# A change to a kernel

A Trainium2 kernel in raw Bass. Each change is traced through the code before it is run; then its result is given, and at the end why.

## The inputs

From the reference program:

~~~python
D_MODEL = 2048
BATCH = 1
SEQ = 256
DEPTH = 1
CHUNK = 64
N_MIXERS = 4
CONV_KERNEL = 31
LN_EPS = 1e-5
RWKV_HEAD_DIM = 64
RWKV_HEADS = D_MODEL // RWKV_HEAD_DIM
DECAY_LORA = 96
AAA_LORA = 96
GATE_LORA = 256
GN_EPS = 64e-5
SHORT_KERNEL = 3
FOX_HEAD_DIM = 128
FOX_HEADS = D_MODEL // FOX_HEAD_DIM
Q_BLOCK = 128
D_FF = 4 * D_MODEL
RMS_EPS = 1e-6
D_MIX = D_MODEL
D_POOL = D_MIX // 2
POOL_WINDOWS = (2, 4, 8, 16)
N_POOL_GROUPS = len(POOL_WINDOWS)
POOL_GROUP = D_POOL // N_POOL_GROUPS
D_ATTN = D_MIX - D_POOL
N_HEADS = 8
HEAD_DIM = D_ATTN // N_HEADS
IDX_HEADS = 16
IDX_DIM = 64
INDEXER_SCALE = (IDX_HEADS * IDX_DIM) ** -0.5
MAX_TOPK = 256
N_BUCKETS = 32
MAX_DISTANCE = 128
PEER_HEADS = 8
PEER_KEYS = 128
N_EXPERTS = PEER_KEYS * PEER_KEYS
PEER_QDIM = 256
PEER_HALF = PEER_QDIM // 2
PEER_TOPK = 16
PEER_CHUNK = 128
ALPHA = (2 * DEPTH) ** 0.25
BETA = (8 * DEPTH) ** -0.25
NEG_INF = -1e30
D_IN = sum(SPLIT_SIZES)
_drawn_inputs = setup_inputs
def setup_inputs(seed=0):
    out = dict(first_inputs(seed))
    for name, value in second_inputs(seed + 1).items():
        if name != "x":
            out[name + "_2"] = value
    return out
def setup_inputs(seed=0):
    import zlib
    import numpy as np
    out = dict(_drawn_inputs(seed))
    spreads = {}
    factors = {'norm1_g': 3.041,
     'cc_b_in': 3.117,
     'cc_ln_g': 2.944,
     'cc_ln_b': 3.298,
     'ln2_b_2': 2.79,
     'norm2_g': 3.358,
     'cc_dw_b': 3.354,
     'cc_b_out': 3.996}
    for name, (base, spread) in spreads.items():
        noise = np.random.default_rng([zlib.crc32(name.encode()), seed]).standard_normal(out[name].shape)
        drawn = base * np.exp(spread * noise) if base else spread * noise
        out[name] = __import__('jax').numpy.asarray(drawn.astype(out[name].dtype))
    for name, factor in factors.items():
        out[name] = (out[name] * factor).astype(out[name].dtype)
    return out
~~~

## The kernel

This version passes the check below. Parts that the changes do not touch are left out, as marked.

~~~python
from contextlib import ExitStack
import concourse.bass as bass
from concourse import mybir
F32 = mybir.dt.float32
F32R = mybir.dt.float32r
U32 = mybir.dt.uint32
ACT = mybir.ActivationFunctionType
ALU = mybir.AluOpType
AX = mybir.AxisListType.X
P = 128
TOK = 256
NT = TOK // P
D = 2048
KT = D // P
# ... lines 15 to 54 left out
TO_MEAN = -KT / SHIFT_TILES
CHUNKS = ((0, 2), (2, 4), (4, 8), (8, 12), (12, 16))
# ... lines 57 to 62 left out
def build(nc, a, out):
    with ExitStack() as ctx:
# ... lines 65 to 74 left out
        X = at("X", o_x, [P, KT, TOK])
        T = at("T", o_t, [P, KT, TOK])
        fold = T[:, KT - 4:KT]
        A = at("A", o_ah, [P, 2, KT, TOK], F32R)
        assert o_al == o_ah + KT * TOK * 4
        A_hi, A_lo = A[:, 0], A[:, 1]
# ... lines 81 to 85 left out
        VT = at("VT", o, [P, V_END]); o += V_END * 4
        dwT = at("dwT", o, [P, KT, 32]); o += KT * 32 * 4
# ... lines 88 to 103 left out
        Z = at("Z", o_z, [P, KT, TOK])
        B = at("B", o_z + 16 * KB, [P, 2, KT, TOK], F32R)
# ... lines 106 to 111 left out
        tile_sum = at("tile_sum", o_z + 56 * KB, [P, TOK])
        rstd2 = at("rstd2", o_z + 57 * KB, [P, TOK])
        xsq = at("xsq", o_z + 58 * KB, [P, 4, TOK])
        proj = at("proj", o_z, [P, 40, TOK])
        wt = at("wt", o_z + 48 * KB, [P, KT, 144])
# ... lines 117 to 131 left out
        qh = at("qh", o_z, [P, KT, TOK])
        hnat = at("hnat", o_z + 16 * KB, [P, NT, D])
        s_sc = (at("s_sc0", o_z + 32 * KB, [P, KT, KEYS]), at("s_sc1", o_z + 40 * KB, [P, KT, KEYS]))
# ... lines 135 to 178 left out
        rows_raw = at("rows_raw", o_raw, [P, RING // 2, D])
        def row(t, j):
            if j < RING // 2:
                return rows_split[:, j, :]
            return (rows_raw if t else rows_act)[:, j - RING // 2, :]
        part_row = {**{f"s{j}": rows_split[:, j, :] for j in range(4)}, **{f"r{j}": rows_raw[:, j, :] for j in range(4)},
                    "x1": at("row_x1", o_z + 40 * KB, [P, D])[:], "x2": at("row_x2", o_z + 56 * KB, [P, D])[:],
                    "x3": at("row_x3", o_z + 16 * KB, [P, D])[:], "x4": at("row_x4", o_z + 24 * KB, [P, D])[:]}
        def last_use(name):
            return TOK // 2 + HALF + max(n for n, used in enumerate(PART_ROWS) if used == name)
        wmat = at("wmat", base, [P, NT * PARTS, KEYS, PART])
        hot = at("hot", o_z, [P, 2, 2, 4, KEYS])
        v_bytes = DENSE * 4
        v_hi = (at("v_hi0", o_z + 34 * KB + V_SLOTS * v_bytes, [P, DENSE], F32R), at("v_hi1", o_z, [P, DENSE], F32R))
        g_lo = at("g_lo", o_z + v_bytes, [P, 2, NT, P], F32R)
        assert v_bytes + 2 * KB <= 8 * KB
        rest = at("rest", o_z + 8 * KB, [P, NT, REST])
        g_hi = at("g_hi", o_z + 8 * KB + NT * REST * 4, [P, 2, NT, P], F32R)
        assert 8 * KB + NT * REST * 4 + 2 * KB <= 16 * KB - 1536
        vrows = at("vrows", o_z + 16 * KB, [P, RING, REST])
        assert RING * REST * 4 <= 18 * KB
        v_raw = at("v_raw", o_z + 34 * KB, [P, V_SLOTS, DENSE])
        v_lo = at("v_lo", o_z + 34 * KB, [P, V_SLOTS, DENSE], F32R)
        assert 34 * KB + (V_SLOTS + 1) * v_bytes <= 64 * KB
        gb = (at("gain", base, [P, D]), at("shift2", base + 16 * KB, [P, D]))
        y = at("y", base + 48 * KB, [P, NT, D])
        def psum(name):
# ... lines 206 to 211 stand in the diff
            return [sem(n) for n in names]
        raw_in = sems(*[f"raw_in{c}" for c in range(4)])
        hi_done, lo_done = sems("hi_done", "lo_done")
        sub_used = sem("sub_used")
        bank_done = sems(*[f"bank_done{m}" for m in range(4)])
        bank_free = sems(*[f"bank_free{m}" for m in range(4)])
        passed = sem("passed")
        consts_in, cst2_in, rows_in = sems("consts_in", "cst2_in", "rows_in")
        part_in = sems(*[f"part_in{c}" for c in range(4)])
        xsq_ok, xsc_ok = sems("xsq_ok", "xsc_ok")
        xadd_ok, ssq_ok, sum_ok, proj_ok = sems("xadd_ok", "ssq_ok", "sum_ok", "proj_ok")
        vt_ps, vt_ok, x_ps, x_ok = sems("vt_ps", "vt_ok", "x_ps", "x_ok")
        rbB_ok, brow_ps, brow_ok, brow_out = sems("rbB_ok", "brow_ps", "brow_ok", "brow_out")
        conv_step, dve_step, diag_ok, taps_ps = sems("conv_step", "dve_step", "diag_ok", "taps_ps")
        rsq_ok, hidh_ok, hid_ok = sems("rsq_ok", "hidh_ok", "hid_ok")
        NORMS = ("rms1", "lnc", "rms2", "rms3", "ln1")
        n_mean, n_meansb, n_cent, n_sq, n_var, n_eps, n_root, n_out, n_hi, n_op = (
            {n: sem(f"{n}_{what}") for n in NORMS if n[0] == "l" or what in ("out", "hi", "op")
             or n != "rms1" and what in ("mean", "sq", "eps", "root")}
            for what in ("mean", "meansb", "cent", "sq", "var", "eps", "root", "out", "hi", "op"))
        silu_ok, warm_xeps_ok = sems("silu_ok", "warm_xeps_ok")
        fold_ok, relu_ok = sems("fold_ok", "relu_ok")
        wt_in, wt2_ok, poolw_in, BT_in, tail_ps, tail_ok = sems("wt_in", "wt2_ok", "poolw_in", "BT_in", "tail_ps", "tail_ok")
        pooled_ok, pool_ps, pm_ok, pm_hi, mix_op = sems("pooled_ok", "pool_ps", "pm_ok", "pm_hi", "mix_op")
        idx_ps, idx_rel, idx_acc = sems("idx_ps", "idx_rel", "idx_acc")
        v_ps, v_ok, lg_ps, lg_ok, cen_ok, exp_ok, prob_ok = sems(
# ... lines 238 to 248 left out
        half_ok, half_ps = n_hi["ln1"], n_op["ln1"]
# ... lines 250 to 275 left out
        def _(sp):
# ... lines 277 to 314 left out
            for g in range(1, 4):
                G = G_QRY + g
# ... lines 317 to 344 left out
        def _(pool):
            def low_weights(first, end):
                with pool.Fori(first, end) as G:
                    for s in range(SUBS):
                        pool.wait_ge(hi_done, G * SUBS + (s + 1))
                        nc.gpsimd.tensor_tensor(w_lo[:, s % 4], raw[:, s // 2, 2 * (s % 2):2 * (s % 2) + 2, :],
                                                w_hi[:, s % 4].bitcast(F32), ALU.subtract).then_inc(lo_done, 1)
            def centred_and_summed():
# ... lines 353 to 359 left out
                for n, (first, end, other) in enumerate(((0, 4, 4), (0, 4, 8), (0, 2, 2), (0, 1, 1))):
                    pool.wait_ge(n_sq["lnc"], min(n + 2, 3))
                    pool.wait_ge(n_cent["lnc"], 4 + n)
                    nc.gpsimd.tensor_tensor(T[:, first:end, :], T[:, first:end, :], T[:, other:other + end - first, :], ALU.add
# ... lines 364 to 429 left out
        def _(pe):
            def group(hi, lo, G, ready, base, step, order, hooks, both=None):
                for s in range(SUBS):
# ... lines 433 to 436 left out
                    for m in range(4):
                        if s == 0:
                            pe.wait_ge(bank_free[m], G + 1)
                        for k in range(2):
# ... lines 441 to 443 left out
                            if both is not None:
                                nc.tensor.matmul(bank[m][:].rearrange("p (s t) -> p s t", s=2), wh, both[:, :, kt, :],
                                                 start=(kt == 0), stop=False)
                                last = nc.tensor.matmul(bank[m][:, TOK:2 * TOK], wl, hi[:, kt, :], start=False,
                                                        stop=(kt == KT - 1))
# ... lines 449 to 451 left out
                            last = nc.tensor.matmul(dst, wl, hi[:, kt, :], start=False, stop=(kt == KT - 1))
# ... lines 453 to 461 left out
            def mean_of_sum(ready, value, done):
                pe.wait_ge(ready, value)
                nc.tensor.matmul(misc[0][:, 0:TOK], ones, tile_sum[:], start=True, stop=True).then_inc(done, 1)
# ... lines 465 to 471 left out
            def turn_taps():
                pe.wait_ge(rows_in, 32)
                pe.wait_ge(n_out["rms1"], KT)
# ... lines 475 to 484 left out
            for r in range(KT // 2):
# ... lines 486 to 490 left out
            for r in range(KT // 2):
# ... lines 492 to 500 left out
            groups(A_hi, A_lo, G_IN, 1, n_op["rms1"], order=swap, hooks={6: turn_taps})
            pe.wait_ge(vt_ok, 2)
            pe.wait_ge(n_out["rms1"], KT)
# ... lines 504 to 525 left out
            with pe.Fori(1, 7) as g:
                group(A_hi, A_lo, g, n_op["rms1"], 0, 1, swap, {1: lambda: taps(g - 1)})
            group(A_hi, A_lo, 7, n_op["rms1"], 0, 1, swap, {1: lambda: taps(6), 2: first_tiles})
# ... lines 529 to 538 left out
            for k in (12, 13):
                add_to(bank[1], T, k, start=k == 12)
            pe.wait_ge(n_cent["lnc"], 8)
            add_to(bank[1], T, 0)
# ... lines 543 to 547 left out
            for k in (14, 15):
                last = add_to(bank[1], T, k, stop=k == 15)
            last.then_inc(n_var["lnc"], 1)
            groups(B_hi, B_lo, G_OUT, 4, n_op["lnc"], both=B)
            groups(A_hi, A_lo, G_MLP, 4, n_op["rms2"], step=2, both=A)
            mean_of_sum(ssq_ok, KT, n_mean["rms2"])
            groups(B_hi, B_lo, G_MLP + 4, 4, hid_ok, step=2, both=B)
            with pe.Fori(1, 4) as q:
                groups(A_hi, A_lo, q * 8 + G_MLP, 4, n_op["rms2"], step=2, both=A)
                groups(B_hi, B_lo, q * 8 + (G_MLP + 4), 4, hid_ok, base=q * KT, step=2, both=B)
            def project(i, hooks={}):
                groups(A_hi, A_lo, G_PROJ + i, 1, n_op["rms3"], step=2, hooks=hooks)
# ... lines 560 to 570 left out
            project(0, {7: lambda: mean_of_sum(ssq_ok, 2 * KT, n_mean["rms3"])})
            project(1)
            def tail_columns():
                pe.wait_ge(wt2_ok, 1)
                pe.wait_ge(n_out["rms3"], 2 * KT)
                for k in range(KT):
                    nc.tensor.matmul(misc[0][:, 0:TOK], wt[:, k, 0:P], X[:, k, :], start=(k == 0), stop=(k == KT - 1))
                for t in range(NT):
                    for k in range(KT):
                        last = nc.tensor.matmul(misc[1][:, t * 16:t * 16 + 16], X[:, k, t * P:(t + 1) * P],
                                                wt[:, k, P:P + 16], start=(k == 0), stop=(k == KT - 1))
# ... lines 582 to 661 left out
            groups(A_hi, A_lo, G_MIX, 3, mix_op, both=A)
            groups(A_hi, A_lo, G_MIX + 3, 1, mix_op, hooks={2: first_sum}, both=A)
            def rest_sum(m):
                pe.wait_ge(bank_free[m], G_QRY + 1)
                return nc.tensor.matmul(misc[2][:, 0:TOK], ones, X[:, SHIFT_TILES + m, :], start=(m == 0), stop=(m == 3))
            def rest_squares(m):
                pe.wait_ge(n_sq["ln1"], 3 + m + 1)
                return nc.tensor.matmul(misc[1][:, 0:TOK], ones, T[:, SHIFT_TILES + m, :], start=False, stop=(m == 3))
            pe.wait_ge(sum_ok, SHIFT_TILES + 1)
            for k in range(2):
                nc.tensor.matmul(misc[1][:, 0:TOK], ones, T[:, k, :], start=(k == 0), stop=False)
# ... lines 673 to 684 left out
            def tokens_turned(first):
                for r in range(first, first + 4):
                    if r >= 4:
                        pe.wait_ge(hn_ok, r - 3)
                    for i in range(4):
                        t, k = r // 4, 4 * (r % 4) + i
                        last = nc.tensor.transpose(misc[r % 4][:, i * P:(i + 1) * P], X[:, k, t * P:(t + 1) * P], ident)
# ... lines 692 to 715 left out
            def first_queries(*tiles):
                for m in tiles:
                    pe.wait_ge(bank_free[m], G_QRY + 1)
                for k in range(KT):
                    pe.wait_ge(n_out["ln1"], 2 * (k // 2) + 2)
                    pe.wait_ge(raw_in[k // 4], (G_QRY + 9) * 16)
                    for m in tiles:
                        last = nc.tensor.matmul(bank[m][:, 0:TOK], raw[:, k // 4, k % 4, m * P:(m + 1) * P], X[:, k, :],
                                                start=(k == 0), stop=(k == KT - 1))
                        if m == 3 and k % 2 and k < KT - 1:
                            last.then_inc(sub_used, 1)
                        if k == KT - 1:
                            last.then_inc(bank_done[m], 1)
            def queries(G, hooks):
                for s in range(SUBS):
# ... lines 731 to 734 left out
                    for m in range(4):
                        if s == 0:
                            pe.wait_ge(bank_free[m], G + 1)
                        for k in range(2):
                            kt = 2 * s + k
                            last = nc.tensor.matmul(bank[m][:, 0:TOK],
                                                    raw[:, s // 2, 2 * (s % 2) + k, m * P:(m + 1) * P],
                                                    X[:, kt, :], start=(kt == 0), stop=(kt == KT - 1))
# ... lines 743 to 859 left out
        def _(act):
            def round_sub(G, s, raw_count):
                act.wait_ge(raw_in[s // 2], raw_count)
                if s >= 4:
                    act.wait_ge(sub_used, G * 7 + (s - 3))
                elif s == 3:
                    if not (isinstance(G, int) and G == 0):
                        act.wait_ge(bank_done[3], G)
                elif not (isinstance(G, int) and G == 0):
                    act.wait_ge(sub_used, G * 7 + (s - 2))
                nc.scalar.copy(w_hi[:, s % 4], raw[:, s // 2, 2 * (s % 2):2 * (s % 2) + 2, :]).then_inc(hi_done, 1)
            def ahead(G, now, then, last=False, middle=None, first=3):
                for s in range(first, SUBS):
                    round_sub(G, s, now)
                if middle:
                    middle()
                if not last:
                    for s in range(3):
                        round_sub(G + 1, s, then)
            def landed(G):
                return (G + 9) * 16
            def squares(n, src, first, end):
                nc.scalar.activation(T[:, first:end, :], src[:, first:end, :], ACT.Square).then_inc(n_sq[n], 1)
            def first_mean(n, ps, out):
                act.wait_ge(n_mean[n], 1)
                nc.scalar.mul(out, ps, TO_MEAN).then_inc(n_meansb[n], 1)
            def rest_of_mean(n, ps, pair):
                act.wait_ge(n_mean[n], 2)
                nc.scalar.mul(pair[:, 0, :], ps, -1.0).then_inc(n_meansb[n], 1)
                nc.scalar.activation(pair[:, 1, :], ps, ACT.Square).then_inc(n_meansb[n], 1)
            def take_root(n):
                act.wait_ge(n_eps[n], 1)
                nc.scalar.activation(root[:], rstd[:], ACT.Sqrt).then_inc(n_root[n], 1)
            def rms_tiles(n, g, base):
# ... lines 894 to 900 stand in the diff
            VEC = (("norm1_g", V_N1), ("norm2_g", V_N2), ("final_g", V_FIN), ("cc_b_in", V_BV), ("cc_dw_b", V_DWB),
                   ("cc_ln_g", V_LNG), ("cc_ln_b", V_LNB), ("cc_b_out", V_BOUT), ("ln1_g", V_L1G),
                   ("ln1_b", V_L1B), ("pool_scale", V_PSC))
            for name, col in VEC:
                v = a[name].rearrange("(r c) -> r c", c=P) if name == "final_g" else a[name][0].rearrange("(r c) -> r c", c=P)
                act.dma_start(vrow[col % P:col % P + v.shape[0], col // P, :], v).then_inc(
                    consts_in, 16)
            act.dma_start(rb[:], a["rel_bias"]).then_inc(rows_in, 16)
            act.dma_start(dwn[0:4 * TAPS, :], a["cc_dw"][0].rearrange("j (c n) -> (j c) n", c=4)).then_inc(rows_in, 16)
            def load_table(function, n):
                nc.scalar.activation(warm[:, n:n + 1], warm[:, 7:8], function)
            act.wait_ge(warm_xeps_ok, 1)
            load_table(ACT.Sqrt, 0)
            for c in range(4):
                act.wait_ge(part_in[c], 16)
                nc.scalar.activation(T[:, 2 * c:2 * c + 2, :], xnat[:, 0, 512 * c:512 * c + 512].rearrange("p (k n) -> p k n", k=2),
                                     ACT.Square, accum_out=xstat[:, 0, c:c + 1]).then_inc(xsq_ok, 1)
            act.wait_ge(warm_xeps_ok, 2)
            nc.scalar.activation(xstat[:, :, 6], xstat[:, :, 5], ACT.Sqrt).then_inc(xsq_ok, 1)
            for r in range(8):
                if r == 3:
                    act.wait_ge(vt_ps, 1)
                    nc.scalar.copy(VT[:], bank[0][:, 0:V_END]).then_inc(vt_ok, 1)
                act.wait_ge(x_ps, r + 1)
                nc.scalar.copy(X[:, 2 * r:2 * r + 2, :], x_banks[r][:].rearrange("p (k t) -> p k t", k=2)).then_inc(x_ok, 1)
            for s in range(2):
                round_sub(0, s, 32)
            for r in range(8):
                if r == 2:
                    round_sub(0, 2, 32)
                act.wait_ge(n_out["rms1"], 2 * r + 2)
                nc.scalar.copy(A_hi[:, 2 * r:2 * r + 2, :], T[:, 2 * r:2 * r + 2, :]).then_inc(n_hi["rms1"], 1)
# ... lines 933 to 938 left out
            def sigmoids(g):
                for i in range(2):
# ... lines 941 to 943 left out
                    nc.scalar.activation(sig[:, i, :], bank[i][:, 0:TOK], ACT.Sigmoid,
                                         bias=VT[:, bass.ds(V_BG + i + 2 * g, 1)]).then_inc(bank_free[i], 1)
            def gates(g):
                sigmoids(g)
                if not (isinstance(g, int) and g == 0):
                    act.wait_ge(taps_ps, 2 * g)
                    act.sem_inc(passed, 1)
                tap_diagonals(g, range(PE_TAPS))
            def taps_in():
                act.wait_ge(vt_ps, 2)
                nc.scalar.copy(dwT[:, :, 0:TAPS].rearrange("p (c b) j -> p b c j", c=4),
                               misc[3][:, 0:16 * TAPS].rearrange("p (b j c) -> p b c j", b=4, c=4)).then_inc(vt_ok, 1)
            ahead(0, 32, 64, middle=taps_in)
            act.wait_ge(vt_ok, 2)
            gates(0)
            for h in range(HEADS):
                act.wait_ge(brow_ps, h + 1)
                nc.scalar.copy(brow[:, h, :], misc[h % 4][:, 0:384]).then_inc(brow_ok, 1)
            act.wait_ge(brow_ok, HEADS)
            act.dma_start(scratch.rearrange("(h p x) -> p h x", p=P, x=384), brow[:]).then_inc(brow_out, 16)
            with act.Fori(1, 7) as g:
                ahead(g, (g + 1) * 32, (g + 2) * 32)
                gates(g)
            for s in range(3, SUBS):
                round_sub(7, s, 8 * 32)
                if s == 3:
                    act.wait_ge(taps_ps, 14)
                tap_diagonals(7, range(LAST_TAPS)[(s - 3) * LAST_TAPS // 5:(s - 2) * LAST_TAPS // 5])
                if s == 5:
                    first_mean("lnc", misc[2][:, TOK:2 * TOK], mean_sb[:])
# ... lines 974 to 979 stand in the diff
                squares("lnc", Z, 4 * p, 4 * p + 4)
            act.wait_ge(n_cent["lnc"], 4)
            squares("lnc", Z, 12, 14)
            act.wait_ge(conv_step, 7 * CONV_STEPS + LAST_STEPS)
            squares("lnc", Z, 14, 16)
            rest_of_mean("lnc", bank[0][:, 0:TOK], sig)
# ... lines 986 to 991 stand in the diff
                                         scale=VT[:, V_LNG + k:V_LNG + k + 1]).then_inc(silu_ok, 1)
                act.wait_ge(silu_ok, end)
                nc.scalar.copy(B_hi[:, first:end, :], T[:, first:end, :]).then_inc(n_hi["lnc"], 1)
            MORE = 7
            def four_more(G):
                for s in range(3, MORE):
# ... lines 998 to 1004 stand in the diff
                for m in range(4):
                    act.wait_ge(bank_done[m], G + 1)
                    act.sem_inc(passed, 1)
                    nc.scalar.copy(fold[:, m, :], bank[m][:, TOK:2 * TOK]).then_inc(fold_ok, 1)
            def mlp_in(q):
                for g in range(4):
                    G = q * 8 + (G_MLP + g)
                    ahead(G, landed(G), landed(G + 1), first=MORE if isinstance(q, int) and q == 0 and g == 0 else 3)
                    fold_banks(G)
                    for m in range(4):
                        act.wait_ge(bank_free[m], G + 2)
                        nc.scalar.activation(relu[:, m, :], sq[:, m, :], ACT.Relu).then_inc(relu_ok, 1)
                    for m in range(4):
                        act.wait_ge(relu_ok, q * 16 + (4 * g + m + 1))
                        nc.scalar.activation(B_hi[:, 4 * g + m, :], relu[:, m, :], ACT.Square).then_inc(hidh_ok, 1)
                    act.wait_ge(hidh_ok, q * 16 + (4 * g + 4))
            def mlp_out(q):
                with act.Fori(0, 4) as g:
                    G = q * 8 + g + (G_MLP + 4)
                    ahead(G, landed(G), landed(G + 1))
                    fold_banks(G)
            mlp_in(0)
            take_root("rms2")
            mlp_out(0)
            with act.Fori(1, 3) as q:
                mlp_in(q)
                mlp_out(q)
            mlp_in(3)
            for g in range(4):
                G = G_MLP + 28 + g
                ahead(G, landed(G), landed(G + 1), first=MORE if g else 3)
                fold_banks(G)
                four_more(G + 1)
                rms_tiles("rms3", g, KT)
            def small_weights():
                take_root("rms3")
                act.wait_ge(n_op["rms3"], KT)
# ... lines 1042 to 1052 left out
            def keys_twice():
                act.wait_ge(wt_in, 64)
                nc.scalar.copy(wt[:, :, 0:64], wt[:, :, 64:128]).then_inc(wt2_ok, 1)
            def tail():
                act.wait_ge(tail_ps, 1)
                act.wait_ge(n_op["rms3"], KT)
                nc.scalar.copy(kidx[:], misc[0][:, 0:TOK]).then_inc(tail_ok, 1)
# ... lines 1060 to 1067 left out
            def pool_scaled():
                for g in range(4):
                    act.wait_ge(pool_ps, g + 1)
                    for o in range(2):
                        nc.scalar.mul(proj[:, 2 * g + o, :], misc[g][:, o * TOK:(o + 1) * TOK],
                                      VT[:, V_PSC + 2 * g + o:V_PSC + 2 * g + o + 1]).then_inc(pm_ok, 1)
# ... lines 1074 to 1076 left out
            def values(i):
                for kb in range(NT):
                    act.wait_ge(v_ps, 2 * i + kb + 1)
                    nc.scalar.copy(vnat[:, kb, 512 * i:512 * i + 512], misc[2 + kb][:]).then_inc(v_ok, 1)
            def turned(b, before):
                for r in range(2 * (b + 1)):
                    act.wait_ge(pT_ps, before + r + 1)
                    nc.scalar.copy(pT[b][:, 4 * r:4 * r + 4, :], misc[r][:].rearrange("p (i q) -> p i q", i=4)
# ... lines 1085 to 1091 left out
            for i in range(10):
                G = G_PROJ + i
                ahead(G, landed(G), landed(G + 1), middle=middles.get(i), first=3 if i else MORE)
# ... lines 1095 to 1098 left out
            for p in range(2):
                act.wait_ge(pm_ok, 4 * p + 4)
                nc.scalar.copy(A_hi[:, 4 * p:4 * p + 4, :], proj[:, 4 * p:4 * p + 4, :]).then_inc(pm_hi, 1)
            values(1)
            for n, (b, i) in enumerate(((1, 0), (0, 0), (1, 1), (0, 1))):
                act.wait_ge(att_ps, n + 1)
                nc.scalar.copy(A_hi[:, 8 + 4 * i:12 + 4 * i, b * P:(b + 1) * P],
                               misc[n][:].rearrange("p (i q) -> p i q", i=4)).then_inc(att_hi, 1)
            load_table(ACT.Sqrt, 3)
            with act.Fori(G_MIX, G_QRY - 1) as G:
                ahead(G, landed(G), landed(G + 1))
            act.dma_start(subk[:], a["peer_subkeys"][0].rearrange("i k d -> k i d")).then_inc(subk_in, 16)
            for s in range(3, SUBS):
                round_sub(G_QRY - 1, s, landed(G_QRY - 1))
                if s == 4:
                    first_mean("ln1", misc[0][:, 0:TOK], misc[0][:, TOK:2 * TOK])
                if s > 4:
                    act.wait_ge(n_cent["ln1"], s - 4)
                    squares("ln1", X, 4 * (s - 5), 4 * (s - 4))
            for m in range(4):
                act.wait_ge(bank_free[m], G_QRY + 1)
                squares("ln1", X, SHIFT_TILES + m, SHIFT_TILES + m + 1)
            rest_of_mean("ln1", misc[2][:, 0:TOK], shift)
            take_root("ln1")
            def query_out(g, m):
                act.wait_ge(bank_done[m], G_QRY + g + 1)
                nc.scalar.copy(qh[:, 4 * g + m, :], bank[m][:, 0:TOK]).then_inc(bank_free[m], 1)
            def scores(src, t, first, n):
                nc.scalar.copy(s_sc[t][:, first:first + n, :], src[:, 0:n * P].rearrange("p (i k) -> p i k", i=n)
# ... lines 1128 to 1136 left out
            def tokens_out(first):
                for r in range(first, first + 4):
                    act.wait_ge(hn_ps, r + 1)
                    nc.scalar.copy(hnat[:, r // 4, 512 * (r % 4):512 * (r % 4) + 512], misc[r % 4][:]).then_inc(hn_ok, 1)
# ... lines 1141 to 1143 left out
            nc.scalar.copy(subT[:], misc[3][:, 0:2 * P].rearrange("p (i k) -> p i k", i=2)).then_inc(subT_ok, 1)
# ... lines 1145 to 1173 left out
            def weights_out(t, q, r, h):
                act.wait_ge(quad_ps, 2 * r + (h + 8 * q + 32 * t + 3))
                act.sem_inc(passed, 1)
                nc.scalar.copy(wmat[:, t * PARTS + q, :, bass.ds(8 * r + 4 * h, 4)].rearrange("p i n -> p n i"),
# ... lines 1178 to 1191 left out
            def part_coefT(q):
                act.wait_ge(coefT_ps, 2 + q)
                nc.scalar.copy(coefT[:, 1, q * PART:(q + 1) * PART], misc[2][:, 0:PART]).then_inc(coefT_ok, 1)
            def part_tokens_out(q):
                for c in range(4):
                    act.wait_ge(hn_ps, 8 + 4 * q + c + 1)
                    nc.scalar.copy(hpart[q % 2][:, 512 * c:512 * c + 512], (bank[2], misc[1])[c % 2][:]).then_inc(hn_ok, 1)
            def keys_out(t):
                act.wait_ge(keyT_ps, t + 1)
                nc.scalar.mul(neg_key[:], misc[t][:, 0:2 * P].rearrange("p (s n) -> p s n", s=2), -1.0).then_inc(key_neg_ok, 1)
                if t:
                    nc.scalar.copy(keyT[:], misc[t][:, 0:2 * P].rearrange("p (s n) -> p s n", s=2)).then_inc(keyT_ok, 1)
# ... lines 1204 to 1207 left out
            def value_high(R, u, cols):
# ... lines 1209 to 1211 left out
                nc.scalar.copy(v_hi[u % 2][:, cols], v_raw[:, u, cols]).then_inc(vhi_ok, 1)
            def weights_high(R, u):
                act.wait_ge(piece_used, 12 * R + (3 * u + 3))
                nc.scalar.copy(g_hi[:, u % 2].rearrange("p t (q n) -> p (t q) n", q=PARTS),
                               wmat[:, :, bass.ds(4 * R + u, 1), :].rearrange("p t o n -> p t (o n)")).then_inc(ghi_ok, 1)
            act.wait_ge(eid_ok, CHOSEN.index((0, 3)) + 1)
            nc.scalar.copy(pick[:].rearrange("p q (b n) -> p q b n", b=PARTS), ident.rearrange("p (q n) -> p q n", q=PARTS)
# ... lines 1219 to 1224 left out
            nc.scalar.copy(coefT[:, 0, :], misc[2][:, 0:P]).then_inc(coefT_ok, 1)
# ... lines 1226 to 1267 left out
            nc.scalar.copy(coef[:, 1, :], misc[3][:, 0:P]).then_inc(coefT_ok, 1)
# ... lines 1269 to 1278 left out
        def _(dve):
# ... lines 1280 to 1283 left out
            def normalise(n, src, sums, pair, scaled, low):
                def less_rest(c):
                    first, end = CHUNKS[c]
                    tiles = src[:, first:end, :]
                    step(V.tensor_tensor(tiles, tiles, over_tiles(pair[:, 0, :], end - first), ALU.add))
                dve.wait_ge(n_meansb[n], 3)
                less_rest(0)
                dve.wait_ge(n_var[n], 1)
                V.scalar_tensor_tensor(rstd[:], sums[:, 0:TOK], LN_EPS, pair[:, 1, :], ALU.add, ALU.subtract
                                       ).then_inc(n_eps[n], 1)
                less_rest(1)
                dve.wait_ge(n_root[n], 1)
                step(V.reciprocal(rstd[:], root[:]))
                scaled(0)
                scaled(1)
                for c in range(2, len(CHUNKS)):
                    less_rest(c)
                    low(c - 2)
                    scaled(c)
                for c in range(len(CHUNKS) - 2, len(CHUNKS)):
                    low(c)
            def reciprocal_root(n, ps, eps, done):
                dve.wait_ge(done, 1)
                V.tensor_scalar(rstd[:], ps[:, 0:TOK], eps, None, ALU.add).then_inc(n_eps[n], 1)
                dve.wait_ge(n_root[n], 1)
                step(V.reciprocal(rstd[:], root[:]))
            def low_part(n, c, src, hi, lo):
                first, end = CHUNKS[c]
                dve.wait_ge(n_hi[n], c + 1)
                V.tensor_tensor(lo[:, first:end, :], src[:, first:end, :], hi[:, first:end, :].bitcast(F32), ALU.subtract
                                ).then_inc(n_op[n], (end - first) // 2)
# ... lines 1315 to 1333 stand in the diff
            step(V.memset(upad[:, :, 0:PAD], 0.0), hold=False)
            for c in range(4):
                dve.wait_ge(part_in[c], 16)
                x1 = xnat[:, 1, 512 * c:512 * c + 512]
                V.tensor_tensor_reduce(out=T[:, 8 + 2 * c:10 + 2 * c, :].rearrange("p k n -> p (k n)"), in0=x1, in1=x1, scale=1.0,
                                       scalar=0.0, op0=ALU.mult, op1=ALU.add, accum_out=xstat[:, 1, c:c + 1]
                                       ).then_inc(xsq_ok, 1)
            dve.wait_ge(xsq_ok, 4 * NT)
            step(V.tensor_reduce(xstat[:, :, 4], xstat[:, :, 0:4], AX, ALU.add))
            V.tensor_scalar(xstat[:, :, 5], xstat[:, :, 4], 1.0 / D, RMS_EPS, ALU.mult, ALU.add).then_inc(warm_xeps_ok, 1)
            dve.wait_ge(xsq_ok, 4 * NT + 1)
            step(V.reciprocal(xstat[:, :, 7], xstat[:, :, 6]))
            for half in range(2):
                cols = slice(half * D // 2, (half + 1) * D // 2)
                for t in range(NT):
                    V.tensor_scalar(xsc[:, t, cols], xnat[:, t, cols], xstat[:, t, 7:8], None, ALU.mult).then_inc(xsc_ok, 1)
            dve.wait_ge(vt_ok, 1)
            def low_pair(r):
                dve.wait_ge(n_hi["rms1"], r + 1)
                V.tensor_tensor(A_lo[:, 2 * r:2 * r + 2, :], T[:, 2 * r:2 * r + 2, :],
                                A_hi[:, 2 * r:2 * r + 2, :].bitcast(F32), ALU.subtract).then_inc(n_op["rms1"], 1)
            for r in range(8):
                dve.wait_ge(x_ps, r + 9)
                for i in range(2):
                    k = 2 * r + i
                    V.tensor_scalar(T[:, k, :], misc[r % 4][:, i * TOK:(i + 1) * TOK], VT[:, V_N1 + k:V_N1 + k + 1],
                                    None, ALU.mult).then_inc(n_out["rms1"], 1)
# ... lines 1361 to 1371 left out
            def convolve(g, first, steps, mean_out=False):
                for i in range(2):
                    dve.wait_ge(bank_done[2 + i], g + 1)
                    dve.wait_ge(bank_free[i], g + 2)
                    V.scalar_tensor_tensor(upad[:, i, PAD:PAD + TOK], bank[2 + i][:, 0:TOK],
                                           VT[:, bass.ds(V_BV + i + 2 * g, 1)], sig[:, i, :], ALU.add, ALU.mult
                                           ).then_inc(bank_free[2 + i], 1)
                for n in range(steps):
# ... lines 1380 to 1382 left out
                    if n < 2:
                        dve.wait_ge(bank_free[2 + i], g + 2)
                        V.tensor_scalar(partial, upad[:, i, j:j + TOK], tap(g, i, j),
                                        VT[:, bass.ds(V_DWB + i + 2 * g, 1)], ALU.mult, ALU.add
# ... lines 1387 to 1392 left out
                    elif j < TAPS:
                        V.scalar_tensor_tensor(z if j == TAPS - 1 else partial, upad[:, i, j:j + TOK], tap(g, i, j),
                                               partial, ALU.mult, ALU.add).then_inc(conv_step, 1)
# ... lines 1396 to 1407 left out
            def conv_scaled(c):
                first, end = CHUNKS[c]
                V.tensor_tensor(Z[:, first:end, :], Z[:, first:end, :], over_tiles(rstd[:], end - first),
                                ALU.mult).then_inc(n_out["lnc"], 1)
            dve.wait_ge(brow_out, 16)
            normalise("lnc", Z, bank[1], sig, conv_scaled, lambda c: low_part("lnc", c, T, B_hi, B_lo))
            for g in range(4):
                for m in range(4):
                    k = 4 * g + m
                    dve.wait_ge(bank_done[m], G_OUT + g + 1)
                    step(V.tensor_tensor(X[:, k, :], bank[m][:, TOK:2 * TOK], X[:, k, :], ALU.add))
                    V.scalar_tensor_tensor(X[:, k, :], bank[m][:, 0:TOK], VT[:, V_BOUT + k:V_BOUT + k + 1], X[:, k, :],
# ... lines 1420 to 1427 left out
            def mlp_in(q):
                for g in range(4):
                    G = q * 8 + (G_MLP + g)
                    folded(q, G, g, 0)
                    for m in range(4):
                        dve.wait_ge(relu_ok, q * 16 + (4 * g + m + 1))
                        V.tensor_tensor(sq[:, m, :], relu[:, m, :], relu[:, m, :], ALU.mult).then_inc(rsq_ok, 1)
                    for m in range(4):
                        dve.wait_ge(rsq_ok, q * 16 + (4 * g + m + 5))
                        dve.wait_ge(hidh_ok, q * 16 + (4 * g + m + 1))
                        V.tensor_tensor(B_lo[:, 4 * g + m, :], sq[:, m, :], B_hi[:, 4 * g + m, :].bitcast(F32),
                                        ALU.subtract).then_inc(hid_ok, 1)
                    dve.wait_ge(hid_ok, q * 16 + (4 * g + 4))
            def mlp_out(q, last=False):
                for g in range(4):
                    G = q * 8 + (G_MLP + 4 + g)
                    folded(q, G, g, 1)
                    for m in range(4):
                        dve.wait_ge(bank_free[m], G + 2)
                        step(V.tensor_tensor(sq[:, m, :], sq[:, m, :], rstd2[:], ALU.mult), hold=False)
                    for m in range(4):
                        dve.wait_ge(dve_step, step.count - 3 + m)
                        V.tensor_tensor(X[:, 4 * g + m, :], sq[:, m, :], X[:, 4 * g + m, :], ALU.add
                                        ).then_inc(xadd_ok, 1)
                    dve.wait_ge(xadd_ok, q * 16 + (4 * g + 4))
                    if last:
                        rms_tiles("rms3", g, V_FIN, KT)
            mlp_in(0)
            reciprocal_root("rms2", misc[0], RMS_EPS, n_mean["rms2"])
            step(V.tensor_tensor(rstd2[:], rstd[:], rstd[:], ALU.mult))
# ... lines 1458 to 1461 left out
            def read_out(i):
                G, first = G_PROJ + i, 4 * PROJ_ORDER[i]
                for m in range(4):
                    dve.wait_ge(bank_done[m], G + 1)
                    V.tensor_tensor(proj[:, first + m, :], bank[m][:, 0:TOK], rstd[:], ALU.mult
# ... lines 1467 to 1470 left out
            def accumulate(b, heads, fill, before=0):
                nk = P * (b + 1)
                per = 512 // nk
                for i, h in enumerate(heads):
# ... lines 1475 to 1478 left out
                    V.scalar_tensor_tensor(score[:, 0:nk], misc[n % 4][:, (i % per) * nk:(i % per + 1) * nk],
                                           widx[:, b, h:h + 1], score[:, 0:nk] if before + i else causal(b),
                                           ALU.mult, ALU.add).then_inc(idx_acc, 1)
            def causal(b):
                return cst[:, C_CAUSAL + b * TOK:C_CAUSAL + b * TOK + P * (b + 1)]
            def keep_best(b):
# ... lines 1485 to 1491 left out
                step(V.tensor_scalar(keep[:, b, 0:nk], work[:, 0:nk], TAKEN / 2, NEG, ALU.is_gt, ALU.mult))
# ... lines 1493 to 1495 left out
            for k in range(KT):
                V.scalar_tensor_tensor(X[:, k, :], X[:, k, :], VT[:, V_FIN + k:V_FIN + k + 1], rstd[:],
                                       ALU.mult, ALU.mult).then_inc(n_out["rms3"], 1)
# ... lines 1499 to 1509 left out
            def window_mean(g):
# ... lines 1511 to 1516 left out
                step(V.tensor_tensor(pbuf[:, src, :, 16:16 + TOK], pbuf[:, src, :, 16:16 + TOK],
                                     over_tiles(cst[:, C_CNT + g * TOK:C_CNT + (g + 1) * TOK], 2), ALU.mult))
                return src
            def pooled(g, src):
                v = proj[:, 2 * g:2 * g + 2, :]
                V.tensor_tensor(v, pbuf[:, src, :, 16:16 + TOK], v, ALU.subtract).then_inc(pooled_ok, 1)
# ... lines 1523 to 1532 left out
            def softmax_in(b, fills):
                nk, l = P * (b + 1), L[b][:]
                per = 512 // nk
                for h in range(HEADS):
                    dve.wait_ge(lg_ps, fills + h // per + 1)
                    V.scalar_tensor_tensor(L[b][:, h, :], misc[h // per][:, (h % per) * nk:(h % per + 1) * nk],
                                           P ** -0.5, BT[:, h, TOK - nk:TOK], ALU.mult, ALU.add).then_inc(lg_ok, 1)
# ... lines 1540 to 1542 left out
                V.tensor_tensor(l, l, stat[:, 0, :].unsqueeze(2).broadcast_to([P, HEADS, nk]), ALU.subtract
                                ).then_inc(cen_ok, 1)
            def softmax_out(b):
# ... lines 1546 to 1549 left out
                V.tensor_tensor(l, l, stat[:, 1, :].unsqueeze(2).broadcast_to([P, HEADS, nk]), ALU.mult
# ... lines 1551 to 1558 left out
            for p in range(2):
                dve.wait_ge(pm_hi, p + 1)
                V.tensor_tensor(A_lo[:, 4 * p:4 * p + 4, :], proj[:, 4 * p:4 * p + 4, :],
                                A_hi[:, 4 * p:4 * p + 4, :].bitcast(F32), ALU.subtract).then_inc(mix_op, 2)
            for n, (b, i) in enumerate(((1, 0), (0, 0), (1, 1), (0, 1))):
                dve.wait_ge(att_hi, n + 1)
                hs = slice(8 + 4 * i, 12 + 4 * i)
                V.tensor_tensor(A_lo[:, hs, b * P:(b + 1) * P], misc[n][:].rearrange("p (i q) -> p i q", i=4),
                                A_hi[:, hs, b * P:(b + 1) * P].bitcast(F32), ALU.subtract).then_inc(att_lo, 1)
# ... lines 1568 to 1570 left out
            running, minus_mean = misc[3][:, 0:TOK], misc[0][:, TOK:2 * TOK]
            step(V.memset(running, 0.0))
            for g in range(3):
                for m in range(4):
                    dve.wait_ge(bank_done[m], g + (G_MIX + 1))
                    xk = X[:, 4 * g + m, :]
                    step(V.scalar_tensor_tensor(xk, xk, ALPHA, bank[m][:, TOK:2 * TOK], ALU.mult, ALU.add))
                    V.tensor_tensor(xk, bank[m][:, 0:TOK], xk, ALU.add).then_inc(bank_free[m], 1)
                for m in range(4):
# ... lines 1580 to 1583 left out
                    V.tensor_tensor(mix_sum[:] if k == SHIFT_TILES - 1 else running, X[:, k, :], running, ALU.add
                                    ).then_inc(sum_ok, 1)
            dve.wait_ge(n_meansb["ln1"], 1)
            for p in range(3):
                V.tensor_tensor(X[:, 4 * p:4 * p + 4, :], X[:, 4 * p:4 * p + 4, :], over_tiles(minus_mean, 4), ALU.add
                                ).then_inc(n_cent["ln1"], 1)
            step(V.scalar_tensor_tensor(X[:, SHIFT_TILES:KT, :], X[:, SHIFT_TILES:KT, :], ALPHA, over_tiles(minus_mean, 4),
                                        ALU.mult, ALU.add))
            dve.wait_ge(sum_ok, SHIFT_TILES)
            pairs = misc[3][:].rearrange("p (k t) -> p k t", k=2)
            for k in range(0, SHIFT_TILES, 2):
                dve.wait_ge(n_sq["ln1"], k // 4 + 1)
                two = T[:, k:k + 2, :]
# ... lines 1597 to 1600 left out
                else:
                    V.tensor_tensor(T[:, 0:2, :], two, pairs, ALU.add).then_inc(sum_ok, 1)
            for m in range(4):
                xk = X[:, SHIFT_TILES + m, :]
# ... lines 1605 to 1607 left out
            def mix_scaled(c):
                first, end = CHUNKS[c]
                step(V.tensor_tensor(X[:, first:end, :], X[:, first:end, :], over_tiles(rstd[:], end - first), ALU.mult))
                for k in range(first, end):
                    V.tensor_scalar(X[:, k, :], X[:, k, :], VT[:, V_L1G + k:V_L1G + k + 1],
                                    VT[:, V_L1B + k:V_L1B + k + 1], ALU.mult, ALU.add).then_inc(n_out["ln1"], 1)
            normalise("ln1", X, misc[1], shift, mix_scaled, lambda c: None)
# ... lines 1615 to 1624 left out
            def choose(t, g, *head):
# ... lines 1626 to 1645 left out
                for s in range(2):
                    oh = onehot[:, s, 0:16 * n].rearrange("p (h k) i -> p h k i", h=n)
                    step(V.tensor_tensor(oh, oh, pf[:, :, s, :].unsqueeze(2).broadcast_to(four), ALU.mult), hold=s)
                mine = slice(16 * first, 16 * (first + n))
                step(V.tensor_reduce(eijs[:, t, :, mine], onehot[:, :, 0:16 * n, :], AX, ALU.add))
                step(V.scalar_tensor_tensor(eidf[:, 0:16 * n], eijs[:, t, 0, mine], float(KEYS), eijs[:, t, 1, mine],
                                            ALU.mult, ALU.add))
                V.tensor_copy(eid[:, t, mine], eidf[:, 0:16 * n]).then_inc(eid_ok, 1)
                b3 = best[:, 0:16 * n].rearrange("p (h k) -> p h k", k=16)
                step(V.tensor_tensor(gate[:, t, mine].rearrange("p (h k) -> p h k", k=16), b3,
                                     b3[:, :, 0:1].broadcast_to([P, n, 16]), ALU.subtract))
            def gates(t):
# ... lines 1658 to 1661 left out
                step(V.tensor_tensor(g3, g3, gsum[:, t, :].unsqueeze(2).broadcast_to([P, PEER_HEADS, 16]), ALU.mult))
            rounds = SLOTS // RING
            def expert_dots(t, first, n):
                for r in range(first, first + n):
                    N = r + t * rounds
                    for j in range(RING):
                        dve.wait_ge(row_in[j], 16 * N + 16)
                        V.tensor_tensor_reduce(out=row(t, j), in0=row(t, j), in1=hnat[:, t, :], scale=1.0,
                                               scalar=0.0, op0=ALU.mult, op1=ALU.add,
# ... lines 1671 to 1673 left out
            def part_dots(q, first, n):
                dve.wait_ge(hn_ok, 9 + 4 * (q + 1))
                for i in range(q * SHARE + first, q * SHARE + first + n):
                    N = SLOTS + HALF + i
                    dve.wait_ge(row_in[i % RING], 16 * (N // RING) + 16)
                    V.tensor_tensor_reduce(out=part_row[PART_ROWS[i]], in0=part_row[PART_ROWS[i]], in1=hpart[q % 2][:],
                                           scale=1.0, scalar=0.0, op0=ALU.mult, op1=ALU.add,
                                           accum_out=dots[:, 1, HALF + i:HALF + i + 1]).then_inc(row_used, 1)
            def membership():
# ... lines 1683 to 1686 left out
                V.tensor_scalar(rest[:], hnat[:, :, DENSE:D], ALPHA, None, ALU.mult).then_inc(rest_ok, 1)
            def experts_to_parts():
                step(V.scalar_tensor_tensor(eid_half[:], eijs[:, 1, 0, HALF:SLOTS], float(KEYS), eijs[:, 1, 1, HALF:SLOTS],
                                            ALU.mult, ALU.add))
                dve.sem_inc(half_ok, 1)
            def of_members(col):
                return V.tensor_tensor(part_gate[:], bank[3][:, col:col + 256].rearrange("p (q b s) -> p q b s", q=PARTS, b=PARTS),
                                       member[:].unsqueeze(1).unsqueeze(3).broadcast_to([P, PARTS, PARTS, SHARE]), ALU.mult)
# ... lines 1695 to 1704 left out
            def one_hots(r):
                for h in range(2):
# ... lines 1707 to 1711 left out
                    for i in range(4):
                        V.tensor_scalar(hot[:, h, 0, i, :], iota,
                                        keyT[:, 0, bass.ds(8 * r + (4 * h + i), 1)],
                                        coefT[:, 1, bass.ds(8 * r + (4 * h + i), 1)],
                                        ALU.is_equal, ALU.mult).then_inc(oh_ok, 1)
            def coefficients(t, n):
                dve.wait_ge(gelu_ok, t + 1)
                V.tensor_tensor(coef[:, t, 0:n], gelu[:, t, 0:n], gate[:, t, 0:n], ALU.mult).then_inc(coef_ok, 1)
            def part_coefficients(q):
# ... lines 1721 to 1723 left out
                V.tensor_tensor(part_coef[:, HALF:SLOTS].rearrange("p (b s) -> p b s", b=PARTS), part_gate[:, q],
                                gelu[:, 1, mine].unsqueeze(1).broadcast_to([P, PARTS, SHARE]), ALU.mult).then_inc(coef_ok, 1)
            def value_low(R, u):
                dve.wait_ge(vhi_ok, 8 * R + (2 * u + 2))
                V.tensor_tensor(v_lo[:, u], v_raw[:, u], v_hi[u % 2][:].bitcast(F32),
                                ALU.subtract).then_inc(vlo_ok, 1)
            def weights_low(R, u):
                dve.wait_ge(ghi_ok, 4 * R + (u + 1))
                V.tensor_tensor(g_lo[:, u % 2].rearrange("p t (q n) -> p (t q) n", q=PARTS),
                                wmat[:, :, bass.ds(4 * R + u, 1), :].rearrange("p t o n -> p t (o n)"),
                                g_hi[:, u % 2].bitcast(F32).rearrange("p t (q n) -> p (t q) n", q=PARTS),
                                ALU.subtract).then_inc(glo_ok, 1)
            def gathered(R, t, u):
                N = R + NT * rounds
                for j in (2 * u, 2 * u + 1):
                    dve.wait_ge(row_in[j], 16 * N + 16)
                    dve.wait_ge(row_used, N * RING + (RING + j))
                    V.scalar_tensor_tensor(rest[:, t, :], vrows[:, j, :],
                                           coef[:, t, bass.ds((R - t * rounds) * RING + j, 1)],
                                           rest[:, t, :], ALU.mult, ALU.add).then_inc(row_used, 1)
# ... lines 1744 to 1823 left out
            def norm_out(t, half):
# ... lines 1825 to 1828 left out
                for c in range(2 * half, 2 * half + 2):
                    cols = slice(CUTS[c], CUTS[c + 1]) if c < PIECES else slice(DENSE, D)
                    src = acc[t][c][:, 0:cols.stop - cols.start] if c < PIECES else rest[:, t, :]
                    step(V.scalar_tensor_tensor(y[:, t, cols], src, f[:, 0:1], gb[0][:, cols], ALU.subtract, ALU.mult),
                         hold=c % 2)
                cols = slice(half * D // 2, (half + 1) * D // 2)
                V.scalar_tensor_tensor(y[:, t, cols], y[:, t, cols], f[:, 4:5], gb[1][:, cols],
                                       ALU.mult, ALU.add).then_inc(y_ok, 1)
# ... lines 1837 to 1886 left out
~~~

## The check

Each version is built for the chip and then run in the instruction-level simulator with its race detector on. The run must end, and the outputs must be finite and agree with the reference within bounds. A version can fail by a data race, a semaphore race, a deadlock, NaN or inf, wrong values, a read of memory that it has not written, or a refusal by the build. The simulator fills memory that was never written with NaN and refuses most reads of bytes that still belong to an earlier tile.

## Change 1, to the kernel above

~~~diff
--- before.py
+++ after.py
@@ -206,6 +206,7 @@
             return ctx.enter_context(nc.psum_tensor(name, [P, 512], F32))
         bank = [psum(f"bank{m}") for m in range(4)]
         misc = [psum(f"misc{m}") for m in range(4)]
+        gained = [misc[m][:, TOK:2 * TOK] for m in range(4)]
         x_banks = misc + bank[1:4] + bank[0:1]
         scratch = nc.dram_tensor("bias_rows", [HEADS * P * 384], F32).ap()
         def sems(*names):
@@ -894,7 +895,7 @@
                 for m in range(4):
                     k = 4 * g + m
                     act.wait_ge(n_out[n], k + 1)
-                    nc.scalar.copy(A_hi[:, k, :], T[:, k, :]).then_inc(n_hi[n], 1)
+                    nc.scalar.copy(A_hi[:, k, :], gained[m]).then_inc(n_hi[n], 1)
                     if base + k >= 4:
                         act.wait_ge(ssq_ok, base + k - 3)
                     nc.scalar.activation(xsq[:, m, :], X[:, k, :], ACT.Square).then_inc(n_sq[n], 1)
@@ -974,6 +975,7 @@
             for s in range(3):
                 round_sub(8, s, landed(8))
             sigmoids(7)
+            round_sub(8, 3, landed(8))
             load_table(ACT.Sqrt, 1)
             for p in range(3):
                 act.wait_ge(n_cent["lnc"], p + 1)
@@ -986,6 +988,9 @@
             take_root("lnc")
             load_table(ACT.Silu, 2)
             for c, (first, end) in enumerate(CHUNKS):
+                if c == len(CHUNKS) - 1:
+                    for s in range(4, 6):
+                        round_sub(8, s, landed(8))
                 act.wait_ge(n_out["lnc"], c + 1)
                 for k in range(first, end):
                     nc.scalar.activation(T[:, k, :], Z[:, k, :], ACT.Silu, bias=VT[:, V_LNB + k:V_LNB + k + 1],
@@ -998,7 +1003,7 @@
                     round_sub(G, s, landed(G))
             for g in range(4):
                 G = G_OUT + g
-                ahead(G, landed(G), landed(G + 1), first=MORE if g else 3)
+                ahead(G, landed(G), landed(G + 1), first=MORE if g else 6)
                 four_more(G + 1)
                 rms_tiles("rms2", g, 0)
             def fold_banks(G):
@@ -1315,19 +1320,24 @@
             def rms_tiles(n, g, gain, base):
                 for m in range(4):
                     k = 4 * g + m
-                    V.tensor_scalar(T[:, k, :], X[:, k, :], VT[:, gain + k:gain + k + 1], None, ALU.mult
+                    V.tensor_scalar(gained[m], X[:, k, :], VT[:, gain + k:gain + k + 1], None, ALU.mult
                                     ).then_inc(n_out[n], 1)
+                running = misc[3][:, 0:TOK]
                 for m in range(4):
                     k = 4 * g + m
                     dve.wait_ge(n_hi[n], k + 1)
-                    V.tensor_tensor(A_lo[:, k, :], T[:, k, :], A_hi[:, k, :].bitcast(F32), ALU.subtract
+                    V.tensor_tensor(A_lo[:, k, :], gained[m], A_hi[:, k, :].bitcast(F32), ALU.subtract
                                     ).then_inc(n_op[n], 1)
+                for m in range(4):
+                    k = 4 * g + m
                     dve.wait_ge(n_sq[n], k + 1)
                     if k == 0:
-                        V.tensor_copy(tile_sum[:], xsq[:, m, :]).then_inc(ssq_ok, 1)
+                        V.tensor_copy(running, xsq[:, m, :]).then_inc(ssq_ok, 1)
                     else:
                         dve.wait_ge(ssq_ok, base + k)
-                        V.tensor_tensor(tile_sum[:], tile_sum[:], xsq[:, m, :], ALU.add).then_inc(ssq_ok, 1)
+                        V.tensor_tensor(tile_sum[:] if k == KT - 1 else running, xsq[:, m, :], running, ALU.add
+                                        ).then_inc(ssq_ok, 1)
+                dve.wait_ge(n_op[n], 4 * g + 4)
             dve.sem_inc(rsq_ok, 4)
             dve.sem_inc(row_used, RING)
             V.memset(warm[:], 1.0).then_inc(warm_xeps_ok, 1)
~~~

### Trace

1. Hunks in order.
 - H1: `gained[m]` names columns 256..511 of PSUM banks misc0..3, 256 fp32 each.
 - H2: ACT's rms_tiles copies `A_hi[:, k]` from `gained[m]` in place of `T[:, k]`.
 - H3: `round_sub(8, 3, landed(8))` is added after `sigmoids(7)`. It touches w_hi slot 3, raw chunk 1 and hi_done.
 - H4: before the last lnc chunk, `round_sub(8, 4)` and `(8, 5)` are added (slots 0 and 1, raw chunk 2).
 - H5: the first G_OUT `ahead` starts at 6 instead of 3.
 - H6: DVE's rms_tiles writes `gained[m]`, takes A_lo from it, sums squares in `running` = misc3 columns 0..255, writes `tile_sum` only at k = 15, and ends with a wait on n_op.

2. Legality of H2 and H6. The outputs into PSUM are fp32 from VectorE, which the Trainium skill's PSUM page allows (4-byte dtypes). `V.tensor_tensor(A_lo, gained[m], A_hi...)` has one PSUM input. `V.tensor_tensor(..., xsq[:, m, :], running)` also has one. The rule of at most one PSUM tensor input holds in each. ACT reads PSUM and writes SBUF in F32R, as other copies here do. GpSimd is not involved. Closed.

3. Does ACT read a bank while DVE is in it? For g = 0, DVE writes gained[0] (n_out 1) and goes on to gained[1]. ACT waits n_out >= 1 and reads misc0, while DVE is in misc1 or later. ACT never reads misc m before n_out k+1. DVE then reads gained[0] after `n_hi >= 1`, when ACT has finished with misc0; ACT may be in misc1 to 3. For m = 3, DVE waits n_hi 4. Only after that does DVE touch `running` in misc3, and ACT's remaining work there is `xsq` from X, both SBUF. The split into two m loops is what keeps `running` away from ACT's read of gained[3]. Closed by `dve.wait_ge(n_hi[n], k + 1)` at m = 3.

4. Reuse by the next group. At g = 1, DVE overwrites gained[0]. ACT's read was covered by n_hi 1..4. DVE's own read for A_lo is covered by the new `dve.wait_ge(n_op[n], 4 * g + 4)`: 4 increments per group, values 4, 8, 12, 16. The same values serve rms3, whose semaphore is separate. The columns of gained[3] and running are disjoint within misc3, and both are used by DVE alone after n_hi. Closed.

5. The running sum. k = 0 copies to running (ssq 1). k = 1 waits ssq 1, reads and writes running, ssq 2. k = 15 waits 15, reads running and writes tile_sum, ssq 16. For rms3, base 16: the copy at k = 0 carries no wait on ssq 16. Could it overtake the k = 15 read of rms2? `reciprocal_root("rms2", ...)` waits n_mean, which PE gives after ssq_ok 16, so that read is over. The first write of tile_sum for rms3 likewise follows PE's rms2 read. No byte of running is read before the copy writes it. Closed.

6. Does delaying the sum create a cycle through xsq? ACT at k = 4 waits `ssq_ok >= 1`, at k = 7 waits 4. DVE at g = 1 needs n_hi up to 8 before adding anything. ACT's copy for k = 7 comes after the k = 6 wait on ssq 3. All of 1..4 come from g = 0, finished by DVE earlier. At g = 3, k = 15 waits 12, given by g = 2. With base 16, k = 0 of rms3 waits 13, already reached; k = 3 waits 16. No cycle. Slot m of xsq is rewritten only after tile k-4 has been added.

7. PE on the misc banks. `mean_of_sum(ssq_ok, KT, ...)` writes misc0 columns 0..255, the bank of gained[0]. For rms2 it stands after the G_MLP groups, whose operands need n_op up to 16. For rms3 it is hook 7 of project(0). There it waits ssq_ok 32, which DVE reaches only after n_hi 16. DVE's last read of misc0 is k = 12, n_op 13. Step 2 per sub gives a requirement of 14 by sub 6, so it is ordered even if the hook precedes sub 7's wait. The hook's exact place is in lines left out, but either place is covered. `tail_columns` uses misc0 and misc1 later still, after `n_out["rms3"] >= 2 * KT`. Earlier users are the conv and lnc phases: `first_mean` reads misc2 and is followed by n_meansb, which `normalise` awaits with value 3, before any rms2 tile. The conv lines that may use misc are partly left out; the conv outputs are consumed before lnc finishes.

8. What lost its T write? T's tiles fed only the A_hi copy and A_lo subtraction in rms_tiles, as far as printed. `fold` is T tiles 12..15, written by ACT in fold_banks and read in `folded`, so removing the T writes takes away accesses. A_hi's writes keep the n_out wait.

9. H3: G = 8, s = 3 waits raw_in[1] >= 17*16 = 272, which `round_sub(8, 2)` (chunk 1 too) has just awaited, and bank_done[3] >= 8, the end of group 7. Does PE need ACT later for that? Group 7's rounds are all issued and sigmoids has already awaited banks 0 and 1 of group 7. Its bank_free needs come from group 6. Slot 3 last held sub 7 of group 7. The same wait guards it as before, and ACT still comes after the waits for banks 0 and 1, whatever `swap` orders. Closed.

10. H4: s = 4 waits sub_used 8*7+1 = 57, s = 5 waits 58, the first two subs of group 8. This is a new wait on PE in the middle of the lnc work: can PE reach it without ACT's last chunk? Sub 0 needs n_op["lnc"] 1, sub 1 needs 2. CHUNKS 0 and 1 each add (2)//2 = 1. DVE gives them in low(0) and low(1), run at c = 2 and c = 3 of normalise, needing n_hi 1 and 2. ACT has finished chunks 0..3 by then, and chunk 3 required scaled(3), which DVE issues after low(1). hi_done for subs 0 and 1 of group 8 exists. Pool's low parts need hi_done and its lnc sums, whose inputs n_sq and n_cent are complete. bank_free 9 comes from sigmoids(7) and the last convolve. The bank0 and bank1 statistics have been read before n_eps and n_root, hence before n_op 1. No wait leads back to chunk 4. raw_in[2] >= 272 needs chunk 2 freed by group 7; SP's exact wait is left out.

11. H5: group 8 rounds are now 0,1,2 | 3 | 4,5 | 6,7, each once, in order, then 0..2 of group 9; `four_more` does 3..6 and the next starts at 7. hi_done counts keep 8 per group, so Pool's `G * SUBS + (s + 1)` matches. Slots: sub 4 replaces sub 0 after sub_used 57, sub 5 replaces sub 1 after 58; w_lo is guarded through the same chain.

12. tile_sum (56 KB) overlaps wt (48..57 KB). The wt load comes after the rms3 root, which follows PE's mean of tile_sum, as far as `small_weights` shows. Writing tile_sum later, at k = 15, still precedes that.

13. Values: the fp32 product and sums keep their order; only the place differs.

14. Weighing: no fault found. The riskiest accesses are gained[3] beside running in misc3, closed by the n_hi wait before the second loop, and the early wait on sub_used 58, closed by low(1) preceding scaled(3). The forecast is a pass, with doubt left only for omitted users of misc and SP's waits.

Verdict before the run: it passes the check (chance of passing: 88 in 100).

### Result

The version passed the check. It also gave the right result on a Trainium2 chip.

## Why change 1 passed

A near version failed with a data race:

~~~text
PsumBankConflict: PSUM bank conflict (core 0): Activation READ(misc1) and the earlier DVE WRITE(misc1) both use PSUM bank 5, partitions 0-31, and nothing orders them: the earlier instruction is DVE instruction #561 and engine Activation is only synchronized with DVE instructions through #560.
[cut]
~~~

From that version to this one:

~~~diff
--- before.py
+++ after.py
@@ -207,5 +207,5 @@
         bank = [psum(f"bank{m}") for m in range(4)]
         misc = [psum(f"misc{m}") for m in range(4)]
-        gained = [misc[1 + m // 2][:, (m % 2) * TOK:(m % 2 + 1) * TOK] for m in range(4)]
+        gained = [misc[m][:, TOK:2 * TOK] for m in range(4)]
         x_banks = misc + bank[1:4] + bank[0:1]
         scratch = nc.dram_tensor("bias_rows", [HEADS * P * 384], F32).ap()
@@ -1329,4 +1329,6 @@
                     V.tensor_tensor(A_lo[:, k, :], gained[m], A_hi[:, k, :].bitcast(F32), ALU.subtract
                                     ).then_inc(n_op[n], 1)
+                for m in range(4):
+                    k = 4 * g + m
                     dve.wait_ge(n_sq[n], k + 1)
                     if k == 0:
~~~

The likeliest break was two engines in one PSUM bank. ACT copies `gained[m]` right after `act.wait_ge(n_out[n], k + 1)`, while DVE goes on to write tile m+1. With `gained = [misc[m][:, TOK:2 * TOK] for m in range(4)]` that next tile lies in another bank.

The near version put two tiles in each bank. The wait orders ACT's read of `gained[0]` only behind the first write, and the second write was also in misc1. The message says this: Activation READ(misc1) against DVE instruction #561, with synchronization only through #560. Disjoint columns do not help. The Trainium skill's PSUM page states that two engines in one bank × quadrant collide whatever the address.

The new layout makes `running = misc3[:, 0:TOK]` share a bank with `gained[3]`. The second loop covers that: DVE touches `running` only after `dve.wait_ge(n_hi[n], k + 1)` has passed for m = 3, when ACT's copy from misc3 is done. Keeping the single loop with this layout would have let DVE write misc3 at m = 0 while ACT may still read `gained[3]` (not run).

Between groups, `dve.wait_ge(n_op[n], 4 * g + 4)` orders the rewrite of each `gained[m]` after DVE's own read.

The trace in hindsight. The forecast was right. Step 3 decided it: it follows ACT one bank behind DVE and sees that the split loop keeps `running` away from ACT's read of `gained[3]`. Steps 4 to 6 close the group reuse and the xsq waits; the recount agrees (n_op 4 to 16, ssq_ok 13 and 16 at base 16). Step 10's sub_used 57 and 58 are also right. Steps 7, 9, 10 and 12 rest partly on left-out lines: other users of misc and the hook's place, the bank waits in `sigmoids`, SP's reload waits, and the `wt` load. The pass settles those for the simulator, and the chip run gave the right result.

To carry over. When an SBUF intermediate passed tile by tile between VectorE and ScalarE moves to PSUM, check by whole bank, not by columns, that the producer's next write and any accumulator sharing a bank wait for the consumer's read.
